# A change to a kernel

A Trainium2 kernel in raw Bass. Each change is traced through the code before it is run; then its result is given, and at the end why.

## The inputs

From the reference program:

~~~python
D_MODEL = 1024
BATCH = 1
SEQ = 512
DEPTH = 2
CHUNK = 64
Q_BLOCK = 128
EPS = 1e-5
D_FF = ((8 * D_MODEL // 3 + 127) // 128) * 128
N_A_LAYERS = DEPTH // 2
N_B_LAYERS = DEPTH - N_A_LAYERS
SSM_EXPAND = 2
SSM_D_INNER = SSM_EXPAND * D_MODEL
SSM_HEAD_DIM = 64
SSM_HEADS = SSM_D_INNER // SSM_HEAD_DIM
SSM_GROUPS = 8
SSM_HEADS_PER_GROUP = SSM_HEADS // SSM_GROUPS
SSM_STATE = 128
SSM_CONV = 4
SSM_BLOCK = CHUNK
SSM_CONV_DIM = SSM_D_INNER + 2 * SSM_GROUPS * SSM_STATE
SSM_IN_DIM = SSM_D_INNER + SSM_CONV_DIM + SSM_HEADS
DIFF_HEAD_DIM = 64
DIFF_HEADS = D_MODEL // (2 * DIFF_HEAD_DIM)
DIFF_QK_DIM = DIFF_HEADS * 2 * DIFF_HEAD_DIM
DIFF_V_DIM = DIFF_HEADS * 2 * DIFF_HEAD_DIM
ROPE_THETA = 10000.0
kernel_name = "yoco_mamba2_diffattn_macaron"
_drawn_inputs = setup_inputs
def setup_inputs(seed: int = 0) -> dict:
    key = jax.random.key(seed)
    ks = iter(jax.random.split(key, 32))
    f32 = jnp.float32
    def nrm(shape, fan_in):
        return jax.random.normal(next(ks), shape, f32) * (fan_in ** -0.5)
    def gain(shape):
        return 1.0 + 0.02 * jax.random.normal(next(ks), shape, f32)
    x = jax.random.normal(next(ks), (BATCH, SEQ, D_MODEL), f32)
    dt0 = jnp.exp(jax.random.uniform(next(ks), (N_A_LAYERS, SSM_HEADS), f32,
                                     math.log(1e-3), math.log(1e-1)))
    return {
        "x": x,
        "ffn1_norm": gain((DEPTH, D_MODEL)),
        "ffn1_w_in": nrm((DEPTH, D_MODEL, 2 * D_FF), D_MODEL),
        "ffn1_w_out": nrm((DEPTH, D_FF, D_MODEL), D_FF),
        "mixer_norm": gain((DEPTH, D_MODEL)),
        "ffn2_norm": gain((DEPTH, D_MODEL)),
        "ffn2_w_in": nrm((DEPTH, D_MODEL, 2 * D_FF), D_MODEL),
        "ffn2_w_out": nrm((DEPTH, D_FF, D_MODEL), D_FF),
        "ssm_w_in": nrm((N_A_LAYERS, D_MODEL, SSM_IN_DIM), D_MODEL),
        "ssm_conv_w": nrm((N_A_LAYERS, SSM_CONV, SSM_CONV_DIM), SSM_CONV),
        "ssm_conv_b": 0.02 * jax.random.normal(next(ks), (N_A_LAYERS, SSM_CONV_DIM), f32),
        "ssm_dt_bias": dt0 + jnp.log(-jnp.expm1(-dt0)),
        "ssm_a_log": jnp.log(jax.random.uniform(next(ks), (N_A_LAYERS, SSM_HEADS), f32, 1.0, 16.0)),
        "ssm_d": 1.0 + 0.1 * jax.random.normal(next(ks), (N_A_LAYERS, SSM_HEADS), f32),
        "ssm_norm": gain((N_A_LAYERS, SSM_D_INNER)),
        "ssm_w_out": nrm((N_A_LAYERS, SSM_D_INNER, D_MODEL), SSM_D_INNER),
        "kv_norm": gain((D_MODEL,)),
        "w_kv": nrm((D_MODEL, DIFF_QK_DIM + DIFF_V_DIM), D_MODEL),
        "attn_w_q": nrm((N_B_LAYERS, D_MODEL, DIFF_QK_DIM), D_MODEL),
        "attn_lambda": 0.1 * jax.random.normal(next(ks), (N_B_LAYERS, 4, DIFF_HEAD_DIM), f32),
        "attn_subln": gain((N_B_LAYERS, 2 * DIFF_HEAD_DIM)),
        "attn_w_o": nrm((N_B_LAYERS, DIFF_V_DIM, D_MODEL), DIFF_V_DIM),
        "final_norm": gain((D_MODEL,)),
    }
def setup_inputs(seed=0):
    import zlib
    import numpy as np
    out = dict(_drawn_inputs(seed))
    spreads = {}
    factors = {'ffn1_norm': 4.29,
     'ffn2_norm': 6.773,
     'ssm_norm': 3.407,
     'kv_norm': 18.367,
     'attn_subln': 59.008,
     'final_norm': 7.994}
    for name, (base, spread) in spreads.items():
        noise = np.random.default_rng([zlib.crc32(name.encode()), seed]).standard_normal(out[name].shape)
        drawn = base * np.exp(spread * noise) if base else spread * noise
        out[name] = __import__('jax').numpy.asarray(drawn.astype(out[name].dtype))
    for name, factor in factors.items():
        out[name] = (out[name] * factor).astype(out[name].dtype)
    return out
~~~

## The kernel

This version passes the check below. Parts that the changes do not touch are left out, as marked.

~~~python
from contextlib import ExitStack
import math
import numpy as np
import concourse.bass as bass
from concourse import mybir
F32 = mybir.dt.float32
F32R = mybir.dt.float32r
ALU = mybir.AluOpType
ACT = mybir.ActivationFunctionType
AXX = mybir.AxisListType.X
P = 128
S = 512
D = 1024
# ... lines 14 to 29 left out
SCALE = 64 ** -0.5
SLOTS = 4
UK = 4
# ... lines 33 to 37 left out
def plan(stop):
    unit, pair, at = 0, X_PAIRS, {}
    phases = []
    for name, pairs, units in PHASES:
        assert unit % SLOTS == 0 and pair % 2 == 0
# ... lines 43 to 49 left out
def build_trunk(nc, t, stop=None):
# ... lines 51 to 53 left out
    with ctx:
# ... lines 55 to 59 left out
            def tile(self, name, shape, dtype=F32):
                size = 4 * math.prod(shape[1:])
                size = (size + 31) // 32 * 32
                assert self.at + size <= self.end, (name, self.at + size - self.end)
                got = nc.alloc_sbuf_tensor_at(name, shape, dtype, offset=self.at)
                self.at += size
                return got
# ... lines 67 to 74 left out
        raw = [glob.tile(f"w_raw{s}", [P, UK * 256]) for s in range(SLOTS)]
        whi = [glob.tile(f"w_hi{s}", [P, UK * 256], F32R) for s in range(SLOTS)]
        wlo = [glob.tile(f"w_lo{s}", [P, UK * 256], F32R) for s in range(SLOTS)]
        rstd = glob.tile("rstd", [P, S])
        rms_tok = glob.tile("rms_tok", [P, S // P])
        inv_tok = glob.tile("inv_rms_tok", [P, S // P])
        buf_a = glob.tile("gate_or_squares", [P, 2, S])
        buf_b = glob.tile("up_or_square_sum", [P, 2, S])
        ident = glob.tile("ident", [P, P])
# ... lines 84 to 88 left out
        rest = Region(arena_off + arena_size, end - arena_off - arena_size)
# ... lines 90 to 95 left out
        gain_rows = rest.tile("gain_rows", [NG - 16, P])
        conv_rows = rest.tile("conv_rows", [P, P])
# ... lines 98 to 114 left out
        cbm = rest.tile("cb_masked", [P, S])
        prev = rest.tile("state_before", [P, NC - 1, HG * HP])
        cw = rest.tile("conv_w_b", [P, 5, 32])
        dskip = rest.tile("d_skip", [P, KI])
        mask = rest.tile("causal", [P, P])
        tok_all = rest.tile("cum_dt_tok", [P, 2, NC, HEADS])
        gtok = rest.tile("cum_dt_group", [P, 2, NC, HG])
        dte = rest.tile("to_end", [P, NC, HG])
        cd = rest.tile("block_decay", [P, HG, NC])
        gcw = [rest.tile(f"group_conv{r}", [P, 5, 4]) for r in range(2)]
        gdn = [rest.tile(f"group_d_norm{r}", [P, 2, 2]) for r in range(2)]
        dt_bias = rest.tile("dt_bias", [P, 1])
        a_neg = rest.tile("minus_a", [P, 1])
        yrms = rest.tile("y_rms", [P, NC])
        yinv = rest.tile("y_inv_rms", [P, NC])
# ... lines 130 to 135 left out
        dt_e = dtr.tile("dt_e", [P, S])
        dt_u = dtr.tile("dt_u", [P, S])
        dt_ln = dtr.tile("dt_ln", [P, S])
        dt_r = dtr.tile("dt_r", [P, S])
        dt_t = dtr.tile("dt_t", [P, S])
        dt_c = dtr.tile("dt_c", [P, S])
        y_hi = Region(group_off, KI * S * 4).tile("y_hi", [P, KI, S], F32R)
        y_lo = Region(arena_off, KI * S * 4).tile("y_lo", [P, KI, S], F32R)
        rope = Region(arena_off, arena_size)
        cos_t = rope.tile("cos_t", [P, S])
        sin_t = rope.tile("sin_t", [P, S])
        rot = rope.tile("rot", [P, P])
        heads_out = [rope.tile(f"heads_out{r}", [P, 2, S]) for r in range(2)]
        att = Region(rope.at, arena_off + arena_size - rope.at)
        o_all = att.tile("o_t", [P, AH, S])
        o_hi = att.tile("o_hi", [P, AH, S], F32R)
        o_lo = att.tile("o_lo", [P, AH, S], F32R)
        q_cur = [att.tile(f"q_cur{r}", [P, S]) for r in range(2)]
        k_cur = [att.tile(f"k_cur{r}", [P, S]) for r in range(2)]
        v_cur = [att.tile(f"v_cur{r}", [P, NC, P]) for r in range(2)]
        probs = [att.tile(f"probs{r}", [P, 2, S]) for r in range(2)]
        w_t = [att.tile(f"w_t{r}", [P, S]) for r in range(2)]
        lam_in = att.tile("lam_in", [P, 4, HP])
        lam_pr = att.tile("lam_products", [P, 2, HP])
        lam_s = rest.tile("lam_sums", [P, 2])
        lam = rest.tile("lam", [P, 1])
        mx = [rest.tile(f"row_max{r}", [P, 2]) for r in range(2)]
        nb = [rest.tile(f"minus_max{r}", [P, 2]) for r in range(2)]
        rs = [rest.tile(f"row_sum{r}", [P, 2]) for r in range(2)]
        ri = [rest.tile(f"row_inv{r}", [P, 2]) for r in range(2)]
        c1 = [rest.tile(f"lam_inv{r}", [P, 1]) for r in range(2)]
        orms = rest.tile("o_rms", [P, AH, NC])
        oinv = rest.tile("o_inv_rms", [P, AH, NC])
        g_sub = rest.tile("subln_gain", [P, 1])
        q_dram = nc.dram_tensor("q_scratch", [AH, P, S], F32, kind="Internal").ap()
        k_dram = nc.dram_tensor("k_scratch", [AH, P, S], F32, kind="Internal").ap()
        v_dram = nc.dram_tensor("v_scratch", [AH, P, S], F32, kind="Internal").ap()
        cum_dram = nc.dram_tensor("cum_scratch", [HEADS, S], F32, kind="Internal").ap()
        G = {}
        col = 0
        for name, n in (("ffn1", 16), ("mixer", 16), ("ffn2", 16), ("kv", 8), ("final", 8),
                        ("ssm_norm", 16), ("conv_b", 32), ("subln", 1)):
            G[name] = col
            col += n
        pw = ctx.enter_context(nc.psum_tensor("psum_pairs", [P, 4, S], F32))
        pa = ctx.enter_context(nc.psum_tensor("psum_other", [P, 4, S], F32))
        def sem(name):
            return ctx.enter_context(nc.semaphore(name))
        unit_loaded = [sem(f"unit_loaded{s}") for s in range(SLOTS)]
        hi_ready = sem("hi_ready")
        lo_ready = sem("lo_ready")
        unit_used = sem("unit_used")
        pair_free = sem("pair_free")
        first_gains_loaded = sem("first_gains_loaded")
        consts_loaded = sem("consts_loaded")
        x_loaded = [sem(f"x_loaded{p}") for p in range(X_PAIRS)]
        const_made = sem("const_made")
        first_gains_turned = sem("first_gains_turned")
        first_gains_ready = sem("first_gains_ready")
        gains_turned = sem("gains_turned")
        gains_ready = sem("gains_ready")
        x_turned = sem("x_turned")
        x_hi_ready = sem("x_hi_ready")
        x_split = sem("x_split")
        squared = sem("squared")
        sum_cleared = sem("sum_cleared")
        summed = sem("summed")
        halved = sem("halved")
        part_added = sem("part_added")
        early_sums = sem("early_sums")
        last_squares = sem("last_squares")
        stat_ready = sem("stat_ready")
        rms_ready = sem("rms_ready")
        inv_ready = sem("inv_ready")
        spread_ready = sem("spread_ready")
        rstd_ready = sem("rstd_ready")
        silu_done = sem("silu_done")
        up_scaled = sem("up_scaled")
        hid_made = sem("hid_made")
        hid_hi = sem("hid_hi")
        hid_ready = sem("hid_ready")
        x_scaled = sem("x_scaled")
        y_turned = sem("y_turned")
        out_copied = sem("out_copied")
        left_ready = sem("left_ready")
        right_ready = sem("right_ready")
        stored = sem("stored")
        rope_loaded = sem("rope_loaded")
        head_rotated = sem("head_rotated")
        rope_cos = sem("rope_cos")
        rope_sin = sem("rope_sin")
        heads_ready = sem("heads_ready")
        heads_stored = [sem(f"heads_stored{r}") for r in range(2)]
        lam_loaded = sem("lam_loaded")
        lam_step = sem("lam_step")
        lam_exp = sem("lam_exp")
        head_loaded = [sem(f"head_loaded{r}") for r in range(2)]
        logits_ready = sem("logits_ready")
        masked = sem("masked")
        max_ready = sem("max_ready")
        bias_ready = sem("bias_ready")
        exp_ready = sem("exp_ready")
        inv_rows = sem("inv_rows")
        lam_rows = sem("lam_rows")
        second_ready = sem("second_ready")
        w_ready = sem("w_ready")
        w_turned = sem("w_turned")
        wt_ready = sem("wt_ready")
        pv_done = sem("pv_done")
        o_copied = sem("o_copied")
        o_squared = sem("o_squared")
        o_summed = sem("o_summed")
        o_rms_ready = sem("o_rms_ready")
        o_inv_ready = sem("o_inv_ready")
        o_spread = sem("o_spread")
        o_normed = sem("o_normed")
        o_hi_ready = sem("o_hi_ready")
        o_split = sem("o_split")
        ssm_consts = sem("ssm_consts")
        conv_turned = sem("conv_turned")
        cw_ready = sem("cw_ready")
        wdt_loaded = sem("wdt_loaded")
        wdt_hi_ready = sem("wdt_hi_ready")
        wdt_ready = sem("wdt_ready")
        dt_used = sem("dt_product")
# ... lines 261 to 308 left out
        def psum_pair(j):
            return pw[:, 2 * (j % 2):2 * (j % 2) + 2, :]
        def bc(ap, n):
            return ap.unsqueeze(1).broadcast_to((ap.shape[0], n, ap.shape[1]))
        FFN_STEPS = 11
        ffn_base, norm_no, n = {}, {}, 0
        for name in phases:
            if name.startswith("in"):
                ffn_base[name] = n
                n += FFN_STEPS
        state = 0
        splits_before = {}
        splits = X_PAIRS
        state_of = {}
        for name in phases:
            if name == "in2":
                splits += X_PAIRS
            state_of[name] = state
            splits_before[name] = splits
            if name.startswith("out") or name in ("sout", "wo"):
                state += 1
                splits += X_PAIRS
        final_state = state_of[last] + 1
        def gain_after(name):
            return {"start": G["ffn1"], "out0": G["mixer"], "sout": G["ffn2"], "out1": G["kv"],
                    "kv": G["ffn1"] + 8, "out2": G["mixer"] + 8, "wo": G["ffn2"] + 8,
                    "out3": G["final"]}[name]
        def load_unit(sp, n, j, source, dest=None):
            if not (isinstance(n, int) and n < SLOTS):
                sp.wait_ge(lo_ready, n - SLOTS + 1)
            sp.dma_start(raw[j][:, :] if dest is None else dest, source).then_inc(unit_loaded[j], 16)
        def split_hi(act, n, j, width=UK * 256):
            act.wait_ge(unit_loaded[j], ((n - j) // SLOTS + 1) * 16 if isinstance(n, int) else n)
            return act
        class Units:
            def __init__(self, n0, body, per):
                self.n0, self.body, self.per = n0, body, per
            def slot(self, u):
                return (self.n0 + u) % SLOTS
            def number(self, u):
                return self.body * self.per + (self.n0 + u)
            def loads(self, u):
                return self.body * (16 * self.per // SLOTS) + 16 * ((self.n0 + u) // SLOTS + 1)
        def hi(act, units, u):
            if isinstance(units.body, int) and units.number(u) >= n_units:
                return
            j = units.slot(u)
            act.wait_ge(unit_loaded[j], units.loads(u))
            if not (isinstance(units.body, int) and units.number(u) < SLOTS):
                act.wait_ge(unit_used, units.number(u) - SLOTS + 1)
            act.activation(whi[j][:, :], raw[j][:, :], ACT.Copy).then_inc(hi_ready, 1)
        def lo(dve, units, u):
            if isinstance(units.body, int) and units.number(u) >= n_units:
                return
            j = units.slot(u)
            dve.wait_ge(hi_ready, units.number(u) + 1)
            dve.tensor_tensor(wlo[j][:, :], raw[j][:, :], whi[j][:, :].bitcast(F32),
                              ALU.subtract).then_inc(lo_ready, 1)
        def products(pe, units, u, out, views, last_of_pair, x_hi, x_lo, wait=True):
            j = units.slot(u)
            pe.wait_ge(lo_ready, units.number(u) + 1)
# ... lines 370 to 381 left out
        def in_pairs(pe, name, i, q0, n0, stat=False):
            units = Units(n0, i, 4)
            for r in range(2):
                start = name == "in0" and isinstance(i, int)
                if start and r:
                    pe.wait_ge(pair_free, X_PAIRS)
                if not start:
                    pe.wait_ge(pair_free, i * 2 + (q0 + r - 1))
                for u in range(2):
                    if stat and r == 0:
                        pe.wait_ge(x_split, splits_before[name] - X_PAIRS + 2 * u + 2)
                    products(pe, units, 2 * r + u, psum_pair(r), k_views(4 * u, 4, KD), u == 1,
# ... lines 394 to 410 left out
        def spread_rows(pe, column, done):
            for c in range(S // P):
                last = pe.matmul(pa[:, 3, c * P:(c + 1) * P],
                                 column[:, c:c + 1].broadcast_to((P, P)), ident[:, :],
# ... lines 415 to 419 left out
        def rms_act(act, state):
            act.wait_ge(stat_ready, state + 1)
            act.activation(rms_tok[:, :], pa[:, 3, 0:S // P], ACT.Sqrt, bias=eps_col[:, :],
                           scale=1.0 / D).then_inc(rms_ready, 1)
        def rstd_dve(dve, state):
# ... lines 425 to 427 left out
            dve.tensor_copy(rstd[:, :], pa[:, 3, :]).then_inc(rstd_ready, 1)
# ... lines 429 to 441 left out
        def sq_act(act, state, p, q):
            act.wait_ge(pair_free, q + 1)
            act.wait_ge(summed, state * X_PAIRS + p)
            xs = x[:, 2 * p:2 * p + 2, :] if isinstance(p, int) else x[:, bass.ds(p * 2, 2), :]
            act.activation(buf_a[:, :, :], xs, ACT.Square).then_inc(squared, 1)
        def halve(pool, state):
# ... lines 448 to 454 left out
            for o in range(2):
                if o:
                    pool.wait_ge(part_added, state + 1)
                pool.tensor_tensor(buf_b[:, 0, :], buf_b[:, 0, :], buf_a[:, o, :], ALU.add)\
                    .then_inc((part_added, summed)[o], 1)
        def sum_pool(pool, state, p):
            pool.wait_ge(squared, p + state * X_PAIRS)
            pool.tensor_tensor(buf_b[:, :, :], buf_b[:, :, :], buf_a[:, :, :],
                               ALU.add).then_inc(summed, 1)
        def residual(dve, name, i, r, used, scale, gain):
# ... lines 465 to 467 left out
            dve.scalar_tensor_tensor(xs, psum_pair(r), scale, xs, ALU.mult, ALU.add)\
                .then_inc(pair_free, 1)
            dve.wait_ge(pair_free, p + (at[name][1] + 1))
# ... lines 471 to 477 left out
        def out_dve(dve, name, scale, gain):
            n0, q0, pairs, per = at[name]
            def body(i):
                units = Units(n0, i, 2 * per)
                for r in range(2):
                    for u in range(per):
                        lo(dve, units, r * per + u + LEAD)
                    residual(dve, name, i, r, units.number((r + 1) * per), scale, gain)
# ... lines 486 to 525 left out
        def out_pe(pe, name, n_k, v_hi, v_lo, ready):
            n0, q0, pairs, per = at[name]
            def body(i):
                units = Units(n0, i, 2 * per)
                for r in range(2):
                    pe.wait_ge(pair_free, i * 2 + (q0 + r - 1))
                    for u in range(per):
                        if r == 0:
                            ready(u)
                        products(pe, units, r * per + u, psum_pair(r),
                                 k_views(UK * u, min(UK, n_k - UK * u), n_k), u == per - 1, v_hi, v_lo)
# ... lines 537 to 541 left out
            if name == last:
# ... lines 543 to 546 left out
                last_sums(pe, buf_a[:, 0, :], False)
# ... lines 548 to 555 left out
        def turn_out(pe, p):
# ... lines 557 to 559 left out
            for i in range(S // P):
                for o in range(2):
                    c = (i % 2) * 256 + o * P
                    l = pe.transpose(pa[:, i // 2, c:c + P], x_gain[:, 2 * p + o, i * P:(i + 1) * P],
                                     ident[:, :])
# ... lines 565 to 571 left out
        def out_sp(sp, name, w, n_k, between=None):
            n0, q0, pairs, per = at[name]
            def body(i):
                units = Units(n0, i, 2 * per)
                for r in range(2):
                    for u in range(per):
                        nk = min(UK, n_k - UK * u)
                        load(sp, units, r * per + u, row_unit(w, UK * u, nk, i * 512 + r * 256), nk)
            if name == "sout":
                units = Units(n0, 0, 2 * per)
                for n, (r, u) in enumerate(SOUT_ORDER):
                    load(sp, units, n, row_unit(w, UK * u, UK, r * 256))
                body(1)
                return
            if between is not None:
# ... lines 587 to 592 left out
        def load(sp, units, u, source, nk=UK, wide=256):
            j = units.slot(u)
            if not (isinstance(units.body, int) and units.number(u) < SLOTS):
                sp.wait_ge(lo_ready, units.number(u) - SLOTS + 1)
            dest = raw[j][:, 0:nk * 256].rearrange("p (k c) -> p k c", c=wide)
            sp.dma_start(dest, source).then_inc(unit_loaded[j], 16)
# ... lines 599 to 604 left out
        def turn_x(pe, p):
            pe.wait_ge(x_loaded[p], 16)
            if p >= 2:
                pe.wait_ge(pair_free, p - 1)
            for o in range(2):
                for i in range(S // P):
                    last_t = pe.transpose(turned_banks(p)[:, o, i * P:(i + 1) * P],
                                          x_in[:, i, (2 * p + o) * P:(2 * p + o + 1) * P], ident[:, :])
# ... lines 613 to 638 left out
        def ffn_in_sp(sp, name, w):
            n0, q0, pairs, per = at[name]
            def body(i):
                units = Units(n0, i, 4)
                for r in range(2):
                    for u in range(2):
                        load(sp, units, 2 * r + u, row_unit(w, UK * u, UK, i * 256 + r * F))
# ... lines 646 to 648 left out
        def ffn_in_pe(pe, name):
# ... lines 650 to 653 left out
            if name == "in0":
                pe.wait_ge(consts_loaded, 16 * 8)
                pe.transpose(pa[:, 0, 0:NG - 16], gain_rows[:, :], ident[0:NG - 16, 0:NG - 16])\
                    .then_inc(gains_turned, 1)
                pe.transpose(pa[:, 1, 0:P], conv_rows[:, :], ident[:, :]).then_inc(conv_turned, 1)
        def ffn_in_act(act, name):
# ... lines 660 to 663 left out
            def body(i):
# ... lines 665 to 669 left out
                act.wait_ge(pair_free, i * 2 + (q0 + 1))
                act.activation(buf_a[:, :, :], buf_a[:, :, :], ACT.Silu).then_inc(silu_done, 1)
# ... lines 672 to 681 left out
        def ffn_in_dve(dve, name):
# ... lines 683 to 686 left out
            def body(i):
# ... lines 688 to 693 left out
                dve.tensor_tensor(buf_a[:, :, :], psum_pair(0), bc(rstd[:, :], 2), ALU.mult)\
                    .then_inc(pair_free, 1)
# ... lines 696 to 698 left out
                dve.tensor_tensor(buf_b[:, :, :], psum_pair(1), bc(rstd[:, :], 2), ALU.mult)\
                    .then_inc(pair_free, 1)
                dve.wait_ge(pair_free, i * 2 + (q0 + 2))
                dve.wait_ge(silu_done, i + (f0 + 1))
                dve.tensor_tensor(buf_b[:, :, :], buf_b[:, :, :], buf_a[:, :, :], ALU.mult)\
# ... lines 704 to 720 left out
        eps_col = rest.tile("eps_col", [P, 1])
        zero_col = rest.tile("zero_col", [P, 1])
# ... lines 723 to 733 left out
            def count(self, k=0):
                return self.i * 2 + (self.s0 + k)
# ... lines 736 to 752 left out
        def ssm_pe(pe):
            n0, q0, _, _ = at["ssm"]
            def unit(s, u):
                if not has(s, 0):
                    return
                if u % 2 == 0:
                    pe.wait_ge(pair_free, s.pairs(u // 2 - 1))
                j = (3 * s.s0 + u // 2) % 2
                if u < 4:
                    if isinstance(s.i, int) and s.s0 == 0 and u < 2:
                        pe.wait_ge(x_split, splits_before["ssm"] - X_PAIRS + 2 * u + 2)
                    products(pe, s.units, u, psum_pair(j), k_views(4 * (u % 2), 4, KD), u % 2 == 1,
                             xh, xl)
                else:
                    views = [(u - 4, [(k, k == 0, k * P, k == KD - 1) for k in range(KD)])]
                    products(pe, s.units, u, psum_pair(j), views, u == 5, xh, xl)
# ... lines 769 to 775 left out
            def dt_turn():
                pe.wait_ge(cum_ready, 1)
                idn = ident[DT0:P, DT0:P]
# ... lines 779 to 783 left out
            def part_a(s):
# ... lines 785 to 787 left out
                for c in range(NC):
                    for j in range(2):
                        o = (c % 2) * 256 + j * P
                        pe.transpose(pa[:, c // 2, o:o + P], xv[1 - s.par][:, j, c * L:(c + 1) * L],
                                     ident[:, :])
                for c in range(NC):
                    l = pe.transpose(pa[:, 2, c * P:(c + 1) * P], bcv[:, 0, c * L:(c + 1) * L],
                                     ident[:, :])
# ... lines 796 to 826 left out
            def sout(first, count):
                for n in range(first, first + count):
                    r, u = SOUT_ORDER[n]
                    if u == 0:
                        pe.wait_ge(pair_free, at["sout"][1] + r - 1)
                    pe.wait_ge(y_split, 2 * u + 2)
                    products(pe, sout_units(), n, psum_pair(r), k_views(UK * u, UK, KI), u == 3,
# ... lines 834 to 884 left out
        def ssm_act(act):
# ... lines 886 to 890 left out
            def dt_steps():
# ... lines 892 to 895 left out
                act.activation(dt_e[d, :], dt_e[d, :], ACT.Exp, scale=-1.0).then_inc(dt_s, 1)
# ... lines 897 to 899 left out
            def base(s, group, pre, out, col, done):
                for tt in range(2):
                    act.activation(out[:, tt, :], pre[:, tt, 3:3 + S], ACT.Identity,
                                   bias=gcw[group][:, 4, col + tt:col + tt + 1],
                                   scale=gcw[group][:, 3, col + tt:col + tt + 1]).then_inc(done, 1)
            def y_root(s):
                act.wait_ge(y_stat, s.count(-1))
                act.activation(yrms[:, :], pa[:, 3, 0:NC], ACT.Sqrt, bias=eps_col[:, :],
                               scale=1.0 / 256).then_inc(y_rms, 1)
# ... lines 909 to 916 left out
            def slot(s):
# ... lines 918 to 924 left out
                if has(s, 1):
                    act.wait_ge(params_ready, s.count() * 5)
                    act.wait_ge(pair_free, s.pairs(0))
# ... lines 928 to 957 left out
                if has(s, 0):
                    hi(act, s.units, LEAD + 2)
                    act.wait_ge(pair_free, s.pairs(1))
                    zb = (buf_a, buf_b)[s.par]
                    act.activation(tanh[:, 0:2, :], zb[:, :, :], ACT.Tanh, scale=0.5).then_inc(z_tanh, 1)
# ... lines 963 to 969 left out
                if has(s, 0):
# ... lines 971 to 973 left out
                    act.wait_ge(pair_free, s.pairs(2))
# ... lines 975 to 1001 left out
        def ssm_dve(dve):
            n0, q0, _, _ = at["ssm"]
            d = slice(DT0, P)
            def dt_steps():
                dve.wait_ge(dt_used, 1)
                dve.tensor_tensor(dt_raw[d, :], pa[d, 2, :], rstd[d, :], ALU.mult).then_inc(cum_ready_v, 1)
# ... lines 1008 to 1058 left out
            def slot(s):
# ... lines 1060 to 1062 left out
                if has(s, 1):
                    dve.wait_ge(unit_used, s.units.number(0))
                    dve.tensor_tensor(pre_bc[:, :, 3:3 + S], psum_pair(3 * s.s0 - 1), bc(rstd[:, :], 2),
                                      ALU.mult).then_inc(pair_free, 1)
# ... lines 1067 to 1103 left out
                if has(s, 0):
                    zb = (buf_a, buf_b)[s.par]
                    dve.wait_ge(unit_used, s.units.number(2))
                    dve.tensor_tensor(zb[:, :, :], psum_pair(3 * s.s0), bc(rstd[:, :], 2), ALU.mult)\
                        .then_inc(pair_free, 1)
# ... lines 1109 to 1119 left out
                if has(s, 1):
# ... lines 1121 to 1131 left out
                    dve.tensor_tensor(cbm[:, :].rearrange("p (c l) -> p c l", c=NC),
                                      pa[:, 3, :].rearrange("p (c l) -> p c l", c=NC),
                                      bc(mask[:, :], NC), ALU.mult).then_inc(cbm_ready, 1)
                    dve.wait_ge(cbm_ready, s.count())
                    dve.wait_ge(decay_ready, s.count())
                    dve.tensor_tensor(s.segm[:, :, :], s.segm[:, :, :], bc(cbm[:, :], HG), ALU.mult)\
# ... lines 1138 to 1146 left out
                if has(s, 0):
                    lo(dve, s.units, LEAD + 3)
                    dve.wait_ge(unit_used, s.units.number(4))
                    dve.tensor_tensor(pre_x[:, :, 3:3 + S], psum_pair(3 * s.s0 + 1), bc(rstd[:, :], 2),
                                      ALU.mult).then_inc(pair_free, 1)
# ... lines 1152 to 1183 left out
                if has(s, 1):
# ... lines 1185 to 1193 left out
                    dve.scalar_tensor_tensor(yp, yp, 0.5, (buf_a, buf_b)[1 - s.par][:, :, :], ALU.mult,
# ... lines 1195 to 1206 left out
        def ssm_pool(pool):
# ... lines 1208 to 1224 left out
            def slot(s):
# ... lines 1226 to 1229 left out
                if has(s, 0):
                    group(s)
                    zb = (buf_a, buf_b)[s.par]
# ... lines 1233 to 1238 left out
                if has(s, 1):
                    pool.wait_ge(cd_ready, s.count())
                    pool.wait_ge(conv_done, s.count())
                    pool.tensor_tensor(s.cumb[:, :, :], s.cumb[:, :, :], bc(bcv[:, 1, :], HG), ALU.mult)\
                        .then_inc(c_ready, 1)
            slots(pool, slot)
        def ssm_sp(sp):
            def slot(s):
# ... lines 1247 to 1249 left out
                for u in range(4):
                    load(sp, s.units, u, row_unit(w_ssm, UK * (u % 2), UK, g * 256 + (u // 2) * DI))
# ... lines 1252 to 1256 left out
        class PairSlot:
            def __init__(self, name, i, s0):
                self.i, self.s0, self.name = i, s0, name
                self.n0, self.q0, self.pairs, _ = at[name]
# ... lines 1261 to 1265 left out
            def count(self, k=0):
                return self.i * 2 + (self.s0 + k)
# ... lines 1268 to 1282 left out
        def pair_pe(pe, name):
            def slot(s):
                par = s.s0 % 2
                for u in range(2):
                    if s.work:
                        if u == 0:
                            pe.wait_ge(pair_free, s.count(s.q0 - 1))
                        if s.s0 == 0:
                            pe.wait_ge(x_split, splits_before[name] - X_PAIRS + 2 * u + 2)
                        products(pe, s.units, u, psum_pair(par), k_views(4 * u, 4, KD), u == 1, xh, xl)
                    if s.s0 == 0:
                        (stats, spread_stats)[u](pe, state_of[name])
                    elif u == 0:
                        if name == "q" and not s.work:
                            pe.wait_ge(pair_free, s.count(s.q0 - 1))
                            logits(pe, Step(0, 0))
                        pe.wait_ge(pair_free, s.count(s.q0))
# ... lines 1300 to 1303 left out
                        if s.turn:
                            for c in range(NC):
                                for o in range(2):
                                    w0 = (c % 2) * 256 + o * P
                                    l = pe.transpose(pa[:, c // 2, w0:w0 + P],
                                                     buf_a[:, o, c * P:(c + 1) * P], ident[:, :])
                        else:
                            for o in range(2):
                                l = pe.matmul(pa[:, o, :], rot[:, :], buf_a[:, o, :], start=True, stop=True)
                        l.then_inc(head_rotated, 1)
            pair_slots(pe, name, slot)
        def pair_act(act, name):
            dram = q_dram if name == "q" else k_dram
            def slot(s):
# ... lines 1318 to 1325 left out
                        act.wait_ge(unit_used, s.n0)
                    for dst, src in ((cos_t, t["rope_tables"][0]), (sin_t, t["rope_tables"][1]),
                                     (rot, t["rope_rotation"])):
                        act.dma_start(dst[:, :], src).then_inc(rope_loaded, 16)
                    rms_act(act, state_of[name])
                if s.work:
                    hi(act, s.units, LEAD + 1)
                if name == "q" and not s.work:
                    exps(act, Step(0, 0))
                if s.s0:
                    act.wait_ge(heads_ready, s.done())
                    d = v_dram if s.turn else dram
                    h0 = s.count(-1) * 2 - (8 if s.turn else 0)
                    par = (s.s0 - 1) % 2
                    act.dma_start(d[bass.ds(h0, 2)].rearrange("o p x -> p o x"),
                                  heads_out[par][:, :, :]).then_inc(heads_stored[par], 16)
            pair_slots(act, name, slot)
        def pair_dve(dve, name):
            def slot(s):
                resplit = name == "kv" and not s.work
                if resplit:
                    dve.wait_ge(unit_used, s.units.number(0) - 1)
                    for p in range(2):
# ... lines 1349 to 1356 stand in the diff
                    for p in range(2, X_PAIRS):
                        split_x(dve, splits_before["in2"] - X_PAIRS, p, gain_after("kv"))
                if s.work:
                    lo(dve, s.units, LEAD)
                if s.s0 == 0:
                    rstd_dve(dve, state_of[name])
                    dve.wait_ge(rope_loaded, 16 * 3 * (2 if name == "q" else 1))
                if s.s0:
                    par = (s.s0 - 1) % 2
                    if not s.turn:
                        dve.wait_ge(pair_free, s.count(s.q0))
                        dve.tensor_tensor(buf_b[:, :, :], buf_a[:, :, :], bc(cos_t[:, :], 2), ALU.mult)\
                            .then_inc(rope_cos, 1)
                    if isinstance(s.i, int):
                        dve.wait_ge(heads_stored[par], 16 * ((s.done(-1) + 1 - par) // 2 + 1))
                    else:
                        dve.wait_ge(heads_stored[par], (s.i + 1) * 16)
                    dve.wait_ge(head_rotated, s.done())
                    if s.turn:
                        dve.tensor_copy(
                            heads_out[par][:, :, :].rearrange("p o (c e) -> p o c e", e=P),
                            pa[:, 0:2, :].rearrange("p b (c o e) -> p o (b c) e", c=2, o=2))\
                            .then_inc(heads_ready, 1)
                    else:
                        dve.tensor_tensor(heads_out[par][:, :, :], pa[:, 0:2, :], bc(sin_t[:, :], 2),
# ... lines 1382 to 1391 left out
        def pair_sp(sp, name, w):
            n0, q0, pairs, _ = at[name]
            with sp.Fori(0, pairs // 2) as i:
                units = Units(n0, i, 4)
                for r in range(2):
                    for u in range(2):
                        load(sp, units, 2 * r + u, row_unit(w, UK * u, UK, i * 512 + r * 256))
        class Step:
            def __init__(self, i, u):
                self.i, self.u0, self.u = i, u, u % 8
                self.first = u % 4 == 0
                self.q = u % 4
                self.h = (u % 8) // 4
                self.n = (self.q + 1) * P
                self.par = u % 2
            def count(self, k=0):
                return self.i * 8 + (self.u0 + k)
            def head(self, k=0):
                return self.i * 2 + (self.u0 // 4 + k)
            def exists(self):
                return not isinstance(self.i, int) or 0 <= self.i * 8 + self.u0 < AH * NC
        SUMS = 3 * P
        def att_bodies(eng, body):
            body(0)
            with eng.Fori(1, 3) as i:
                body(i)
            body(3)
        def logits(pe, s):
            if not s.exists():
                return
            if s.first:
                pe.wait_ge(head_loaded[s.h], s.i * 48 + 48 * ((s.u0 // 8) + 1))
            if not (isinstance(s.i, int) and s.count() < 2):
                pe.wait_ge(exp_ready, s.count(-1) * 2)
            for m in range(2):
                d = slice(m * HP, (m + 1) * HP)
                l = pe.matmul(pw[:, 2 * s.par + m, 0:s.n], q_cur[s.h][d, s.q * P:(s.q + 1) * P],
                              k_cur[s.h][d, 0:s.n], start=True, stop=True)
            l.then_inc(logits_ready, 1)
        def att_pe(pe):
            def head_sums(s):
                if not s.exists():
                    return
                h = s.head()
                pe.wait_ge(o_squared, s.head(1))
                for c in range(NC):
                    out = pa[:, 0, SUMS + h * NC + c:SUMS + h * NC + c + 1] if isinstance(h, int) \
                        else pa[:, 0, bass.ds(h * NC + (SUMS + c), 1)]
                    l = pe.matmul(out, buf_b[:, s.h, c * P:(c + 1) * P], ones[:, 0:1], start=True, stop=True)
                l.then_inc(o_summed, 1)
            def turn(s):
                pe.wait_ge(w_ready, s.count(1))
                if not (isinstance(s.i, int) and s.count() < 2):
                    pe.wait_ge(wt_ready, s.count(-1))
                if s.q == 2:
                    head_sums(Step(s.i, s.u0 - 3))
                for b in range(s.q + 1):
                    l = pe.transpose(pa[:, s.par, b * P:(b + 1) * P], probs[s.par][:, 0, b * P:(b + 1) * P],
                                     ident[:, :])
                l.then_inc(w_turned, 1)
            def values(s):
                if not s.exists():
                    return
                pe.wait_ge(wt_ready, s.count(1))
                if s.first and not (isinstance(s.i, int) and s.head() < 2):
                    pe.wait_ge(o_copied, s.head(-1))
                for b in range(s.q + 1):
                    l = pe.matmul(pa[:, 2 + s.h, s.q * P:(s.q + 1) * P], v_cur[s.h][:, b, :],
                                  w_t[s.par][:, b * P:(b + 1) * P], start=b == 0, stop=b == s.q)
                l.then_inc(pv_done, 1)
            def body(i):
                if isinstance(i, int) and i == 0:
                    logits(pe, Step(0, 1))
                for u in range(8):
# ... lines 1466 to 1469 stand in the diff
                    turn(Step(i, u))
                    if not early:
                        values(Step(i, u - 1))
            pe.wait_ge(pair_free, at["q"][1] + at["q"][2])
            att_bodies(pe, body)
            values(Step(3, 7))
            pe.wait_ge(wt_ready, AH * NC)
            head_sums(Step(3, 7))
            pe.wait_ge(o_inv_ready, 1)
            for h in range(AH):
                if h >= 2:
                    pe.wait_ge(o_normed, h - 1)
                for c in range(NC):
                    l = pe.matmul(pa[:, 2 + h % 2, c * P:(c + 1) * P],
                                  oinv[:, h, c:c + 1].broadcast_to((P, P)), ident[:, :],
                                  start=True, stop=True)
                l.then_inc(o_spread, 1)
        def exps(act, s):
            if not s.exists():
                return
            act.wait_ge(bias_ready, s.count(1))
            if not (isinstance(s.i, int) and s.count() < 2):
# ... lines 1492 to 1498 stand in the diff
            act.activation(lam_s[:, :], lam_s[:, :], ACT.Exp).then_inc(lam_exp, 1)
            def copy_turned(s):
                act.wait_ge(w_turned, s.count(1))
                if not (isinstance(s.i, int) and s.count() < 2):
                    act.wait_ge(pv_done, s.count(-1))
                act.activation(w_t[s.par][:, 0:s.n], pa[:, s.par, 0:s.n], ACT.Copy).then_inc(wt_ready, 1)
            def copy_o(s):
                if not s.exists():
                    return
                h = s.head()
                if not (isinstance(h, int) and h < 2):
                    act.wait_ge(o_summed, s.head(-1))
                act.wait_ge(pv_done, s.count(1))
                act.activation(buf_b[:, s.h, :], pa[:, 2 + s.h, :], ACT.Square).then_inc(o_squared, 1)
                act.activation(o_all[:, bass.ds(h, 1), :].squeeze(1) if not isinstance(h, int) else
                               o_all[:, h, :], pa[:, 2 + s.h, :], ACT.Copy).then_inc(o_copied, 1)
            def body(i):
                for u in range(8):
                    exps(act, Step(i, u + 1))
                    copy_turned(Step(i, u))
                    if u in (1, 5):
                        copy_o(Step(i, u - 2))
            att_bodies(act, body)
            copy_o(Step(3, 7))
            act.wait_ge(o_summed, AH)
            act.activation(orms[:, :, :], pa[:, 0, SUMS:SUMS + AH * NC], ACT.Sqrt, bias=eps_col[:, :],
                           scale=1.0 / P).then_inc(o_rms_ready, 1)
            for h in range(AH):
                act.wait_ge(o_normed, h + 1)
                act.activation(o_hi[:, h, :], o_all[:, h, :], ACT.Copy).then_inc(o_hi_ready, 1)
        def row_max(dve, s):
            if not s.exists():
                return
            dve.wait_ge(logits_ready, s.count(1))
# ... lines 1533 to 1541 stand in the diff
            for v in range(2):
                dve.tensor_tensor_reduce(lam_pr[:, v, :], lam_in[:, 2 * v, :], lam_in[:, 2 * v + 1, :],
                                         1.0, 0.0, ALU.mult, ALU.add, lam_s[:, v:v + 1]).then_inc(lam_step, 1)
            dve.wait_ge(lam_exp, 1)
            dve.tensor_tensor(lam[:, :], lam_s[:, 0:1], lam_s[:, 1:2], ALU.subtract).then_inc(lam_step, 1)
            dve.wait_ge(lam_step, 3)
            dve.tensor_scalar(lam[:, :], lam[:, :], LAMBDA_INIT, None, ALU.add).then_inc(lam_step, 1)
            dve.tensor_scalar(g_sub[:, :], gains[:, G["subln"]:G["subln"] + 1], 1.0 - LAMBDA_INIT,
                              None, ALU.mult).then_inc(lam_step, 1)
            dve.wait_ge(lam_step, 5)
            def combine(s):
                dve.wait_ge(exp_ready, s.count(1) * 2)
                dve.reciprocal(ri[s.par][:, :], rs[s.par][:, :]).then_inc(inv_rows, 1)
                dve.wait_ge(inv_rows, s.count(1))
                dve.tensor_tensor(c1[s.par][:, :], ri[s.par][:, 1:2], lam[:, :], ALU.mult)\
                    .then_inc(lam_rows, 1)
                dve.wait_ge(lam_rows, s.count(1))
                p0, p1 = probs[s.par][:, 0, 0:s.n], probs[s.par][:, 1, 0:s.n]
                dve.tensor_scalar(p1, p1, c1[s.par][:, :], None, ALU.mult).then_inc(second_ready, 1)
                dve.wait_ge(second_ready, s.count(1))
                dve.scalar_tensor_tensor(p0, p0, ri[s.par][:, 0:1], p1, ALU.mult, ALU.subtract)\
                    .then_inc(w_ready, 1)
            def body(i):
                for u in range(8):
                    row_max(dve, Step(i, u + 1))
                    combine(Step(i, u))
# ... lines 1568 to 1581 left out
        def att_sp(sp):
# ... lines 1583 to 1586 left out
            def head(i, r):
                h = i * 2 + r
                if not (isinstance(i, int) and i == 0):
                    sp.wait_ge(pv_done, i * 8 + (4 * r - 4))
                for dst, src in ((q_cur[r][:, :], q_dram), (k_cur[r][:, :], k_dram),
                                 (v_cur[r][:, :, :].rearrange("p c e -> p (c e)"), v_dram)):
                    sp.dma_start(dst, src[h] if isinstance(h, int) else
                                 src[bass.ds(h, 1)].rearrange("o p x -> (o p) x"))\
                        .then_inc(head_loaded[r], 16)
            head(0, 0)
            head(0, 1)
            for r in range(2):
                sp.wait_ge(heads_stored[r], 16 * 7)
            with sp.Fori(1, 4) as i:
                head(i, 0)
                head(i, 1)
# ... lines 1603 to 1609 left out
        def _(sp):
# ... lines 1611 to 1634 left out
        def _(pool):
            pool.memset(ident[:, :], 0.0).then_inc(const_made, 1)
            pool.memset(ones[:, :], 1.0).then_inc(const_made, 1)
            pool.wait_ge(const_made, 2)
            pool.affine_select(out=ident[:, :], in_=ident[:, :], compare_op=ALU.not_equal, fill=1.0,
# ... lines 1640 to 1644 left out
            for p in range(1, X_PAIRS - 1):
                pool.wait_ge(squared, p)
                pool.tensor_tensor(buf_b[:, :, :], buf_b[:, :, :], buf_a[:, :, :], ALU.add)\
# ... lines 1648 to 1655 left out
        def _(act):
            act.dma_start(first_rows[:, :], t["ffn1_norm"].flatten().rearrange("(r c) -> r c", c=P))\
                .then_inc(first_gains_loaded, 16)
            for p in range(X_PAIRS):
                act.wait_ge(x_turned, p + 1)
                act.activation(x[:, 2 * p:2 * p + 2, :], turned_banks(p), ACT.Copy).then_inc(pair_free, 1)
# ... lines 1662 to 1681 left out
            for i in range(S // P):
                act.activation(x_out[:, i, 768:D], out_block(3)[:, i, :], ACT.Identity,
                               bias=zero_col[:, :], scale=inv_tok[:, i:i + 1]).then_inc(right_ready, 1)
        @block.vector
        def _(dve):
# ... lines 1687 to 1691 left out
            for p in range(X_PAIRS):
                dve.wait_ge(pair_free, p + 1)
# ... lines 1694 to 1711 left out
            dve.tensor_tensor(buf_a[:, 0, :], buf_a[:, 0, :], buf_a[:, 1, :], ALU.add)\
# ... lines 1713 to 1721 left out
        def _(pe):
            pe.wait_ge(const_made, 3)
            pe.wait_ge(first_gains_loaded, 16)
            pe.transpose(pa[:, 2, 0:16], first_rows[:, :], ident[0:16, 0:16]).then_inc(first_gains_turned, 1)
# ... lines 1726 to 1774 left out
~~~

## The check

Each version is built for the chip and then run in the instruction-level simulator with its race detector on. The run must end, and the outputs must be finite and agree with the reference within bounds. A version can fail by a data race, a semaphore race, a deadlock, NaN or inf, wrong values, a read of memory that it has not written, or a refusal by the build. The simulator fills memory that was never written with NaN and refuses most reads of bytes that still belong to an earlier tile.

## Change 1, to the kernel above

~~~diff
--- before.py
+++ after.py
@@ -1349,8 +1349,9 @@
                         split_x(dve, splits_before["in2"] - X_PAIRS, p, gain_after("kv"))
                 if s.s0:
                     dve.wait_ge(unit_used, s.units.number(0))
-                    dve.tensor_tensor(buf_a[:, :, :], psum_pair(s.s0 - 1), bc(rstd[:, :], 2), ALU.mult)\
-                        .then_inc(pair_free, 1)
+                    dve.scalar_tensor_tensor(buf_a[:, :, :], psum_pair(s.s0 - 1),
+                                             SCALE if name == "q" else 1.0, bc(rstd[:, :], 2),
+                                             ALU.mult, ALU.mult).then_inc(pair_free, 1)
                 if name == "q" and not s.work:
                     row_max(dve, Step(0, 0))
                 if resplit:
@@ -1428,6 +1429,7 @@
                 l = pe.matmul(pw[:, 2 * s.par + m, 0:s.n], q_cur[s.h][d, s.q * P:(s.q + 1) * P],
                               k_cur[s.h][d, 0:s.n], start=True, stop=True)
             l.then_inc(logits_ready, 1)
+        WARM = {0: 1, 3: 1}
         def att_pe(pe):
             def head_sums(s):
                 if not s.exists():
@@ -1466,6 +1468,12 @@
                     early = u % 4 == 3
                     if early:
                         values(Step(i, u - 1))
+                    if u % 4 in WARM:
+                        s = Step(i, u)
+                        if not (isinstance(i, int) and s.head() < 1):
+                            pe.wait_ge(o_copied, s.head())
+                        for _ in range(WARM[u % 4]):
+                            pe.matmul(pa[:, 3 - s.h, :], ident[:, :], q_cur[s.h][:, :], start=True, stop=True)
                     logits(pe, Step(i, u + 2))
                     turn(Step(i, u))
                     if not early:
@@ -1492,7 +1500,7 @@
                 act.wait_ge(w_turned, s.count(-1))
             for m in range(2):
                 act.activation(probs[s.par][:, m, 0:s.n], pw[:, 2 * s.par + m, 0:s.n], ACT.Exp,
-                               bias=nb[s.par][:, m:m + 1], scale=SCALE,
+                               bias=nb[s.par][:, m:m + 1],
                                accum_out=rs[s.par][:, m:m + 1]).then_inc(exp_ready, 1)
         def att_act(act):
             act.wait_ge(lam_step, 2)
@@ -1533,9 +1541,7 @@
             z = pw[:, 2 * s.par:2 * s.par + 2, :]
             dve.memset(z[0:CHUNK, :, s.n - CHUNK:s.n], -1e30).then_inc(masked, 1)
             dve.wait_ge(masked, s.count(1))
-            dve.tensor_reduce(mx[s.par][:, :], z[:, :, 0:s.n], AXX, ALU.max).then_inc(max_ready, 1)
-            dve.wait_ge(max_ready, s.count(1))
-            dve.tensor_scalar(nb[s.par][:, :], mx[s.par][:, :], -SCALE, None, ALU.mult)\
+            dve.tensor_reduce(nb[s.par][:, :], z[:, :, 0:s.n], AXX, ALU.max, negate=True)\
                 .then_inc(bias_ready, 1)
         def att_dve(dve):
             dve.wait_ge(lam_loaded, 16)
~~~

### Trace

1. The hunks in order.
 - Hunk 1 (`pair_dve`): the `tensor_tensor` from `psum_pair(s.s0 - 1)` to `buf_a` becomes `scalar_tensor_tensor` with factor `SCALE` for "q" and 1.0 for "kv". The increment of `pair_free` stays.
 - Hunk 2: the constant `WARM = {0: 1, 3: 1}`.
 - Hunk 3 (`att_pe.body`): for u % 4 in {0, 3}, a conditional wait on `o_copied` and one matmul of `ident` and `q_cur[s.h]` into `pa[:, 3 - s.h, :]`, placed before `logits(Step(i, u + 2))`.
 - Hunk 4 (`exps`): `scale=SCALE` is dropped; the bias stays `nb[s.par]`.
 - Hunk 5 (`row_max`): `mx`, the `max_ready` increment and wait and the `tensor_scalar` go. One `tensor_reduce` with `negate=True` writes `nb[s.par]` and increments `bias_ready`.

2. Hunk 1. Is the new operation legal, and is the factor applied once? The inputs are one PSUM tensor, an immediate and one SBUF tensor (`rstd`), so at most one tensor input comes from PSUM, which the Trainium skill's PSUM page requires. The output is in SBUF. The value is (psum * c) * rstd. The operations after it on q are the rotation matmul and the products with `cos_t` and `sin_t`, all linear, so q reaches `q_dram` multiplied by 0.125. K and V get 1.0. The factor is a power of two, so folding it costs no rounding. The increment is still one per slot, and later waits such as `dve.wait_ge(pair_free, s.count(s.q0))` keep their counts.

3. Hunks 4 and 5, values. Before: exp(SCALE * z - SCALE * max z). After: z already holds the factor, and exp(z' - max z') is the same number if `negate=True` negates the result of the reduction. The masked block is set to -1e30, whose exp is 0 in either form. The meaning of `negate` rests on the builder; the Trainium skill does not say. Nothing printed contradicts negation of the result.

4. Hunk 5, ordering. Can the direct write of `nb[s.par]` overtake the reader two steps back? Take step 4 (par 0). `row_max` waits `logits_ready` >= 5. `logits` for step 4 is preceded by `pe.wait_ge(exp_ready, s.count(-1) * 2)`, that is 6, so the exps of steps 0, 1 and 2 are complete. Step 2 is the last reader of `nb[0]`. The `masked` wait still orders memset before reduce, and `bias_ready` still rises by one per step. The removed same-engine hop through `mx` took its `max_ready` wait along with it. No race here.

5. Hunk 3, first trips with i = 0. `att_bodies` calls `body(0)` with a Python int. At u = 0: `Step(0, 0)`, h = 0, `head()` = 0, so `s.head() < 1` holds and no wait is emitted. The matmul writes bank 3 of `pa`, free of head data as yet. `q_cur[0]` was waited for by `logits(pe, Step(0, 0))` in `pair_pe`, through `head_loaded[0]` >= 48. Then come logits(2), turn(0) and `values(Step(0, -1))`, which returns because it does not exist.
 - u = 1: logits(3), turn(1), values(0). `pv_done` reaches 1.
 - u = 2: logits(4), turn(2), values(1). `pv_done` reaches 2.
 - u = 3: `early` is true, so values(2) comes first and `pv_done` reaches 3. The warm matmul has `head()` = 0, no wait, bank 3. Then logits(5) and turn(3). Because `early` is true, no `values` follows turn(3).

6. Trip u = 4, i = 0. `early` is false (4 % 4 is 0), so nothing is issued before the new block. 4 % 4 is in `WARM`. `Step(0, 4)` has `head()` = 0 * 2 + (4 // 4 + 0) = 1. The test `s.head() < 1` fails, so `pe.wait_ge(o_copied, 1)` is emitted. The matmul would go to `pa[:, 3 - 1, :]`, bank 2, the bank of head 0. `values(Step(0, 3))`, the last quarter of head 0, is issued by `if not early: values(Step(i, u - 1))`, which stands after this wait in TensorE's program.

7. Question: can `o_copied` reach 1 before that `values`? Its only printed increment is in `copy_o`, on the Copy from `pa[:, 2 + s.h, :]`. ScalarE calls `copy_o(Step(i, u - 2))` for u in (1, 5).
 - i = 0, u = 1: `Step(0, -1)` does not exist (0 <= -1 is false), so it returns with no increment.
 - i = 0, u = 5: `Step(0, 3)`, which runs `act.wait_ge(pv_done, s.count(1))` with count(1) = 0 + 3 + 1 = 4.
 `pv_done` stands at 3 after step 5, and only the last matmul in `values` raises it. The fourth increment belongs to `values(Step(0, 3))`.

8. The cycle is therefore: TensorE at u = 4 waits for `o_copied` >= 1; ScalarE's first `copy_o` waits for `pv_done` >= 4; that increment belongs to a matmul behind TensorE's wait. ScalarE even stops sooner, at u = 4: `copy_turned(Step(0, 4))` waits for `w_turned` >= 5, and turn(4) also stands behind TensorE's wait. TensorE's reordering, as the Trainium skill's tensor engine page states it, only pulls weight loads ahead, while matmuls stay in program order; a blocked matmul cannot be passed by the `values` matmul.

9. Could a left-out line raise `o_copied`? All of `att_pe.body` between `for u in range(8)` and `turn` is printed in the diff, and the `values` calls are printed in the kernel above. `copy_o` and its callers are printed, and no other engine's attention code shown increments `o_copied`. The count of the passing code agrees with it as the number of heads copied: `values` on a first step waits `o_copied` >= `s.head(-1)`, two heads back in bank use. The new wait asks for one head more, at a point before the preceding head is finished.

10. The remaining warm trips, briefly. i = 0, u = 7: `head()` = 1, wait `o_copied` >= 1; by then values(3) precedes it in program order, so the key 3 of `WARM` is satisfiable. In the loop, i = 1, u = 0: `head()` = 2, and the wait for `o_copied` >= 2 again precedes `values(Step(1, -1))`, the last step of head 1, so the same cycle would recur. Key 0 is faulty for every head after the first. The guard itself protects real data: without it, the matmul would overwrite the three quarters already in the bank.

11. Weighing. The folding of `SCALE` and the shortened maximum hold, apart from the builder's reading of `negate`. The wait at u = 4 of the first attention body cannot be met on any schedule, and every output depends on attention finishing. Before that point no race or bad read appears in the changed code. The forecast is a deadlock: TensorE on `o_copied` >= 1, with the fourth `pv_done` increment behind it.

Verdict before the run: it deadlocks (chance of passing: 3 in 100).

### Result

The version deadlocked.

~~~text
DeadlockException: Deadlock detected!
simulate(): machine quiescent with 29 timeline(s) still parked — deadlock:
  core 0 I-10421: parked on SemWait { wait: SyncWait { sync_type: semaphore, id: 168, ant_name: Some("pv_done"), wait_mode: sem_ge_reg, wait_value: None, wait_reg: Some("SP_tmp_893") }, receive_overhead_ns: 0 }
  core 0 I-1327: parked on SemWait { wait: SyncWait { sync_type: semaphore, id: 171, ant_name: Some("o_summed"), wait_mode: sem_ge_imm, wait_value: Some(8), wait_reg: None }, receive_overhead_ns: 8 }
  core 0 I-2447: parked on SemWait { wait: SyncWait { sync_type: semaphore, id: 166, ant_name: Some("w_turned"), wait_mode: sem_ge_imm, wait_value: Some(5), wait_reg: None }, receive_overhead_ns: 4 }
  core 0 I-4559: parked on SemWait { wait: SyncWait { sync_type: semaphore, id: 157, ant_name: Some("logits_ready"), wait_mode: sem_ge_imm, wait_value: Some(7), wait_reg: None }, receive_overhead_ns: 7 }
[cut]
~~~

## Trying a fix

Steps 6 to 8 found it: `w_turned` >= 5 is `copy_turned(Step(0, 4))`, and `logits_ready` >= 7 is `row_max(Step(0, 6))`; both producers stand behind TensorE's wait for `o_copied` >= 1. That wait is not in the cut message. Key 0 needs the bank its own head uses next.

~~~diff
--- before.py
+++ after.py
@@ -1471,8 +1471,10 @@
                     if u % 4 in WARM:
                         s = Step(i, u)
-                        if not (isinstance(i, int) and s.head() < 1):
-                            pe.wait_ge(o_copied, s.head())
+                        copied = s.head(-1) if s.first else s.head()
+                        bank = 2 + s.h if s.first else 3 - s.h
+                        if not (isinstance(i, int) and copied < 1):
+                            pe.wait_ge(o_copied, copied)
                         for _ in range(WARM[u % 4]):
-                            pe.matmul(pa[:, 3 - s.h, :], ident[:, :], q_cur[s.h][:, :], start=True, stop=True)
+                            pe.matmul(pa[:, bank, :], ident[:, :], q_cur[s.h][:, :], start=True, stop=True)
                     logits(pe, Step(i, u + 2))
                     turn(Step(i, u))
~~~

On a first step the matmul now writes its own head's bank, before that head's `values`, and waits `o_copied` >= `s.head(-1)`, as those `values` do. The copy it needs ends on work already issued, at u = 4 without any wait. Key 3 keeps its satisfiable wait. The `q_cur` reads precede the `pv_done` counts that free the buffers. The remaining risk is a fault that the deadlock hid, chiefly in `negate=True` or the folded `SCALE`. Chance of passing: 88 in 100.

The patched version passed the check.

The pass confirms that the deadlock is gone and that race checks and output bounds hold; the patched version was not run on a chip. The patch cures the fault: `WARM`, both keys and the folded `SCALE` stay, and only the bank and the awaited count of the key-0 matmul change. No part of the change or overlap is given up. Key 3 needed no mending. `negate=True` was not tested alone.

## Why change 1 failed

A wait must not need work placed behind it in the same engine's program; this follows from the code. Before the change, a first step's `values` waited only for `o_copied` >= `s.head(-1)`, a head whose last matmul was already issued. The Trainium skill's TensorE page keeps matmuls in program order, so a chip would hang too.

The trace in hindsight. The forecast of a deadlock was right. Steps 6 to 8 decided it, and step 8 also named the wait of `copy_turned(Step(0, 4))` that the message shows.

Step 3 left the meaning of `negate=True` to the builder. The patched version keeps it and the folded `SCALE`, and its outputs agree with the reference, so the two work together, though neither was run alone. The repeat in the second body, claimed in step 10, follows from the code; the failing version stopped before reaching it. In the patched version that trip waits for `o_copied` >= 1 instead of 2. The verdict assumes, as step 9 does, that no left-out line raises `o_copied`.

To carry over. When filler matmuls are added to a software-pipelined loop behind a wait for a bank to be drained, check at each head boundary whether the last matmul into that bank is issued before or after the wait. Compare the new semaphore value with the one that the existing guard asks for.
